# A change to a kernel

A Trainium2 kernel in raw Bass. Each change is traced through the code before it is run; then its result is given, and at the end why.

## The inputs

From the reference program:

~~~python
D_MODEL = 1024
BATCH = 1
SEQ = 512
DEPTH = 2
CHUNK = 64
MEM_LEN = 256
N_A_LAYERS = DEPTH // 2
N_B_LAYERS = DEPTH - N_A_LAYERS
MEM_HEADS = 4
MEM_HEAD_DIM = 64
MEM_W = MEM_HEADS * MEM_HEAD_DIM
MAIN_W = D_MODEL - MEM_W
CONV_W = MAIN_W
CONV_K = 3
DIFF_HEAD_DIM = 64
DIFF_HEADS = MAIN_W // (2 * DIFF_HEAD_DIM)
DIFF_QK = DIFF_HEADS * DIFF_HEAD_DIM
ROPE_DIM = DIFF_HEAD_DIM // 4
ROPE_THETA = 500000.0
D_FF = 4 * D_MODEL
Q_BLOCK = 128
EPS = 1e-6
SUBLN_EPS = 1e-5
DEPTH_2 = 1
D_MIX = D_MODEL
CONV_CH = D_MIX // 2
CONV_GROUPS = 8
CONV_WIDTH = 31
SB_HEADS = 8
SB_HEAD_DIM = 64
SB_WIDTH = SB_HEADS * SB_HEAD_DIM
D_FF_2 = int(math.ceil((8 * D_MODEL / 3) / 256) * 256)
IN_COLS = 2 * CONV_CH + 3 * SB_WIDTH
_drawn_inputs = setup_inputs
def setup_inputs(seed=0):
    out = dict(first_inputs(seed))
    for name, value in second_inputs(seed + 1).items():
        if name != "x":
            out[name + "_2"] = value
    return out
def setup_inputs(seed=0):
    import zlib
    import numpy as np
    out = dict(_drawn_inputs(seed))
    spreads = {}
    factors = {'norm_mlp': 3.811,
     'b_q_norm': 8.0,
     'b_subln': 45.368,
     'kv_norm': 5.144,
     'k_norm': 8.0,
     'mem_norm': 8.0,
     'mem_q_norm': 8.0,
     'mem_k_norm': 8.0,
     'conv_b_2': 22.424,
     'conv_ln_g_2': 117.511,
     'conv_ln_b_2': 200.0,
     'g_pre_mix_2': 8.0,
     'attn_norm_g_2': 64.0,
     'g_post_mix_2': 31.494,
     'g_pre_ffn_2': 24.734,
     'g_post_ffn_2': 34.996}
    for name, (base, spread) in spreads.items():
        noise = np.random.default_rng([zlib.crc32(name.encode()), seed]).standard_normal(out[name].shape)
        drawn = base * np.exp(spread * noise) if base else spread * noise
        out[name] = __import__('jax').numpy.asarray(drawn.astype(out[name].dtype))
    for name, factor in factors.items():
        out[name] = (out[name] * factor).astype(out[name].dtype)
    return out
~~~

## The kernel

This version passes the check below. Parts that the changes do not touch are left out, as marked.

~~~python
import itertools
import math
import numpy as np
import concourse.bass as bass
from concourse import mybir
ALU = mybir.AluOpType
ACT = mybir.ActivationFunctionType
AX = mybir.AxisListType
F32 = mybir.dt.float32
F32R = mybir.dt.float32r
BF16 = mybir.dt.bfloat16
T = 512
D = 1024
# ... lines 14 to 21 left out
def pack(inp):
# ... lines 23 to 41 left out
    put("pre_ffn", inp["g_pre_ffn_2"][0])
# ... lines 43 to 64 left out
    def wait_ge(self, sem, value):
        if value > self.met.get(sem.name, 0):
            self.e.wait_ge(sem, value)
            self.met[sem.name] = value
# ... lines 69 to 73 left out
def build(nc, cols, ins, out):
    sems = {}
    def S(name):
        if name not in sems:
            sems[name] = nc.alloc_semaphore(f"s_{name}")
        return sems[name]
# ... lines 80 to 93 left out
    X = sb([128, 4, D])
# ... lines 95 to 97 left out
    RAW = [sb([128, 1024]) for _ in range(N_RAW)]
    WH = [sb([128, 1024], F32R) for _ in range(N_SPLIT)]
    WL = [sb([128, 1024], F32R) for _ in range(N_SPLIT)]
# ... lines 101 to 152 left out
    for j in range(6):
        for c, c0 in enumerate((768, 1536, 0)):
# ... lines 155 to 161 left out
            CH["qb"] = chunk([(wq, 256, 128), (wq, 640, 384)], by(2), gain="mix1")
            CH["kb"] = chunk([(wkv, 256, 128), (wkv, 640, 128), (wkv, 1280, 256)], by(2), gain="kv")
            CH["qa"] = chunk([(wq, 0, 256), (wq, 384, 256)], by(2), gain="mix1")
            CH["ka"] = chunk([(wkv, 0, 256), (wkv, 384, 256)], by(2), gain="kv")
            CH["va"] = chunk([(wkv, 768, 512)], by(2), gain="kv")
            CH["o1", 0] = chunk([(wo, 0, 512)], [[6, 7], [4, 5]])
            CH["o1", 1] = chunk([(wo, 512, 512)], [[6, 7], [4, 5], [0, 1]])
            CH["o2", 0] = chunk([(wo, 0, 512)], [[0, 1], [2, 3]])
            CH["o2", 1] = chunk([(wo, 512, 512)], [[2, 3]])
        for g in range(4):
            for m in range(8):
                SL["up", l, 8 * g + m] = slab([(W["w_up"][l], (8 * g + m) * 128, 128)], 0, 8)
            for n in range(2):
                CH["down", l, g, n] = chunk([(W["w_down"][l][1024 * g:1024 * g + 1024, :], 512 * n, 512)], by(2))
    w2 = W["w_in_2"][0]
    IN_FIRST = ["g0", "v0", "g3", "v3", "g1", "v1", "g2", "v2", "q0", "k0", "q1", "k1"]
    IN_LATER = ["q2", "k2", "q3", "k3"]
    IN_COL = {"v": 0, "g": 512, "q": 1024, "k": 1536}
    def in_tile(x):
        SL["in", x] = slab([(w2, IN_COL[x[0]] + 128 * int(x[1]), 128)], 0, 8)
    for x in IN_FIRST:
        in_tile(x)
    CH["v2"] = chunk([(w2, 2048, 512)], by(2))
# ... lines 185 to 191 stand in the diff
    for g, f in enumerate(FG):
        for m in range(F0[g], F0[g] + f):
            SL["gt", m] = slab([(W["w_gate_2"][0], m * 128, 128)], 0, 8)
            SL["u2", m] = slab([(W["w_up_2"][0], m * 128, 128)], 0, 8)
        w = W["w_down_2"][0][F0[g] * 128:(F0[g] + f) * 128, :]
        if g < 2:
            CH["down2", g, 0] = chunk([(w, 0, 512)], by(2, f))
        DN = [(1, j) for j in range(f // 2)] if g < 2 else [(0, 0), (0, 1), (1, 0), (1, 1), (0, 2), (1, 2)]
        for n, j in DN:
            SL["down2", g, n, j] = slab([(w, 512 * n, 512)], 256 * j, 2)
    NSLAB = len(slabs)
    def raw_loads(i):
        return sum(len(slabs[j][0]) for j in range(i % N_RAW, i + 1, N_RAW))
    def tile_of(c, t):
        return (S("w_used"), c.last + 1) if t == c.tiles - 1 else (S("n_tile"), c.at + t + 1)
    JOB = {n: i for i, n in enumerate(("mem", "mix0", "mlp0", "mix1", "mlp1", "pre_mix", "pre_ffn"))}
    RES = {("wo", 0): 0, ("mlp", 0): 8, ("o1", 0): 40, ("o1", 1): 44, ("o2", 0): 48, ("o2", 1): 52, ("mlp", 1): 56}
    STAT = {n: i for i, n in enumerate(("mem", "mix0", "mlp0", "mix1", "mlp1", "pre_mix", "pre_ffn"))}
    SQN = {n: max(4 * i - 2, 0) for n, i in STAT.items()}
    def x_ready(job, t):
        if job == "mem":
            return S(f"memx{t}"), 16
# ... lines 214 to 220 stand in the diff
        return RS[:, 12 * STAT[job]:12 * STAT[job] + n]
    def rms(job, t=0, n=4):
        return RS[:, 12 * STAT[job] + 4 + t:12 * STAT[job] + 4 + t + n]
    def rms2(job, t=0, n=4):
        return RS[:, 12 * STAT[job] + 8 + t:12 * STAT[job] + 8 + t + n]
    def attention_steps(slots, u0, every, after=0):
        for u in range(8):
            s = u0 + every * u
            slots[s].append(("s", u))
            slots[s + after].append(("x", u))
            slots[s + after + 1].append(("t", u))
            slots[s + after + 2].append(("v", u))
            if u % 2 == 1:
                slots[s + after + 3].append(("o", u // 2))
    PLAN_A = [[] for _ in range(38)]
    PLAN_A[0] += [("na", "k", 0, 0), ("na", "k", 0, 1)]
    PLAN_A[1] += [("nb", "k", 0, 0), ("nb", "k", 0, 1), ("na", "q", 0), ("na", "q", 1)]
    PLAN_A[2] += [("kt", 0, 0), ("kt", 0, 1), ("nb", "q", 0), ("nb", "q", 1), ("na", "q", 2), ("na", "q", 3)]
    PLAN_A[3] += [("qt", 0), ("qt", 1), ("nb", "q", 2), ("nb", "q", 3)]
    PLAN_A[4] += [("qt", 2), ("qt", 3)]
    attention_steps(PLAN_A, 5, 3)
    PLAN_A[29] += [("na", "k", 1, 0), ("na", "k", 1, 1)]
# ... lines 243 to 247 left out
    PLAN_B = [[] for _ in range(len(PIECES) + 8)]
# ... lines 249 to 272 left out
    for s in range(30):
# ... lines 274 to 282 left out
        if s < 24:
            PLAN_B[p + 1].append(("X", s))
# ... lines 285 to 293 left out
    for t in range(4):
        PLAN_B[85 + t].append(("add", ("o1", 0), t))
        PLAN_B[97 + t].append(("add", ("o1", 1), t))
# ... lines 297 to 299 left out
    for n, x in enumerate(IN_FIRST):
# ... lines 301 to 357 left out
        for step in [s for slot in plan for s in slot]:
# ... lines 359 to 377 left out
    USE = {n: i for i, n in enumerate(
        ["mem", "mix0"] + [("A",) + k for k in A.head] + ["mlp0", "mix1"] + B_NORMS
        + ["mlp1", "pre_mix"] + PAIR_NORMS + [("post", 0, t) for t in range(4)] + ["pre_ffn"]
        + [("post", 1, t) for t in range(4)])}
    A.quad, A.after = {}, {}
    for i, a in enumerate(A.head):
        A.quad[a] = i % 2
        A.after[a] = USE[("A",) + list(A.head)[i - 2]] + 1 if i >= 2 else 0
# ... lines 386 to 391 left out
    KMh, KMl, VMh, VMl = zip(*[[top_take([128, 2, 256], F32R) for _ in range(4)] for _ in range(2)])
# ... lines 393 to 404 left out
    MT = [(lambda tk: (tk([128, 2, T]), tk([128, 2, T])))(region()) for _ in range(2)]
# ... lines 406 to 448 left out
    def values_of(g, kb):
        x, h, _ = heads_of(g)
# ... lines 451 to 489 left out
    TF = take([128, 4, D])
# ... lines 491 to 498 left out
        if kind == "tile":
            return in_done(step[1])
        if kind == "cv":
            return S("cv_ev"), step[1] + 1
        if kind == "pt":
            return S("pair_n"), step[1] + 1
        if kind == "ln_var":
            return S("rs_v"), USE["ln",] + 1
        return S("ln_dve"), 4 if kind == "ln_sub" else 8
    def strip_done(name, n, t):
        if t == 3:
            return S("w_used"), (SL["out", n, 3] if name == "out" else SL["down2", 2, n, 2]) + 1
        return S("o_tile" if name == "out" else "d_tile"), 2 * t + n + 1
    def sync_program(e):
        q = Lane(e)
        for t in range(2):
            e.dma_start(MEMX[:, t, :], ins["mem"][0, 128 * t:128 * t + 128, :]).then_inc(S(f"memx{t}"), 16)
        for i, (parts, kt, n, _, _) in enumerate(slabs):
            if i == 2:
                for t in range(4):
                    e.dma_start(X[:, t, :], ins["x"][0, 128 * t:128 * t + 128, :]).then_inc(S(f"x{t}"), 16)
            q.wait_ge(S("w_lo"), 2 * (i - N_RAW) + 2)
            dst = RAW[i % N_RAW][:, 0:kt * n].rearrange("p (k c) -> p k c", k=kt)
# ... lines 522 to 528 stand in the diff
        q = Lane(e)
        TTT = e.tensor_tensor
        for j in range(6):
            z = j % 2
            q.wait_ge(S("edge"), 1)
            q.wait_ge(S("gate"), 3 * j + 2)
            q.wait_ge(S("conv3"), 3 * (j - 1))
            TTT(U3[:, z, 2:T + 2], U1[:, z, :], U2[:, z, :], ALU.mult).then_inc(S("gate_u3"), 1)
            q.wait_ge(S("gate"), 3 * j + 3)
            q.wait_ge(S("conv3"), 3 * j + 3)
            TTT(G[:, z, :], G[:, z, :], Y[:, z, :], ALU.mult).then_inc(S("gate_out"), 1)
        def mlp(l):
            T1, T2 = MT[l]
            for m in range(32):
                z = m % 2
                q.wait_ge(S("relu"), 32 * l + m + 1)
                q.wait_ge(S("h_lo"), 32 * l + m - 1)
                TTT(T2[:, z, :], T1[:, z, :], T1[:, z, :], ALU.mult).then_inc(S("relu2"), 1)
        mlp(0)
        q.wait_ge(*x_ready("mix1", 3))
        e.dma_start(GQ[:, :], ins["b_q_norm"].broadcast_to([128, 64])).then_inc(S("lam_in"), 16)
        e.dma_start(GK[:, :], ins["k_norm"].rearrange("(a b) -> a b", a=1).broadcast_to([128, 64])).then_inc(
            S("lam_in"), 16)
# ... lines 552 to 556 left out
        for w, gain in (("Q", GQ), ("K", GK)):
            for j in range(2):
                g = gain[:, 8 * j:8 * j + 8].unsqueeze(1).broadcast_to([128, 4, 8])
                TTT(TC[w][:, :, j, :], con[:, :, 0, :], g, ALU.mult).then_inc(S("rope_t"), 1)
                TTT(TS[w][:, :, j, :], con[:, :, 1, :], g, ALU.mult).then_inc(S("rope_t"), 1)
        q.wait_ge(S("rope_t"), 8)
        def rope(buf, t):
# ... lines 564 to 576 left out
            TTT(tr, x, s, ALU.mult).then_inc(S("rope"), 1)
            q.wait_ge(S("rope"), 2 * n + 1)
            TTT(x, x, c, ALU.mult).then_inc(S("rope"), 1)
            q.wait_ge(S("rope"), 2 * n + 2)
            TTT(x1, x1, tr[:, :, 8:16], ALU.subtract).then_inc(S("roped"), 1)
            TTT(x2, x2, tr[:, :, 0:8], ALU.add).then_inc(S("roped"), 1)
        for slot in B.plan:
            for s in slot:
                if s[0] in ("na", "nb") and s[1:] in B.rope and (s[0] == "na") == (s[1][0] == "Q"):
                    rope(*s[1:])
                elif s[0] == "C":
# ... lines 588 to 590 left out
                    TTT(lo[:, :], OT[:, :], hi[:, :].bitcast(F32), ALU.subtract).then_inc(S("sub_lo"), 1)
        mlp(1)
        for step in PLAN_C:
            if step[0] == "tile" and step[1][0] == "g":
                j = GATES.index(step[1])
                q.wait_ge(S("sig"), j + 1)
                TTT(T4[:, j % 2, :], T4[:, j % 2, :], RB[:, :], ALU.mult).then_inc(S("sig_r"), 1)
            elif step[0] == "cv":
                taps = CV_GROUPS[step[1]]
                for part in ([k for k in taps if k < 16], [k for k in taps if k >= 16]):
                    if not part:
                        continue
                    n, k0 = len(part), part[0] % 16
                    q.wait_ge(S("w_used"), SL["in", "k3"] + 1)
                    q.wait_ge(S("cw"), 2)
                    if part[0] >= 16:
                        q.wait_ge(S("cv_used"), 1 + (part[-1] >= 26))
                    eye = IDENT.unsqueeze(1).broadcast_to([128, n, 128])
                    at = slice(part[0], part[-1] + 1)
                    for dst, w in ((DH, CWH[:, at].bitcast(F32)), (DL, CWL[:, at])):
                        TTT(dst[:, k0:k0 + n, :], eye, w.unsqueeze(2).broadcast_to([128, n, 128]), ALU.mult).then_inc(
                            S("diag"), 1)
        q.wait_ge(S("values"), 8)
# ... lines 614 to 628 stand in the diff
        at = {"slab": 0}
        def next_slab():
            i = at["slab"]
            at["slab"] += 1
            q.wait_ge(S("w_lo"), 2 * i + 2)
            return i, WH[i % N_SPLIT], WL[i % N_SPLIT]
        def mm3(ps, lh, ll, rh, rl, start, stop, skip=False):
            k = dict(skip_group_check=True) if skip else {}
            mm(ps, lh, rh, start=start, stop=False, **k)
            mm(ps, lh, rl, start=False, stop=False, **k)
            return mm(ps, ll, rh, start=False, stop=stop, **k)
        def no_step(*a):
            pass
        def tile_t(xh, xl, job, bank, free, turn=no_step, step=no_step):
            i, wh, wl = next_slab()
            for k in range(8):
                turn(k)
                q.wait_ge(S("turn_lo"), 8 * JOB[job] + k + 1)
                if k == 0:
                    free()
                m = mm3(banks[bank][:, :], wh[:, k * 128:k * 128 + 128], wl[:, k * 128:k * 128 + 128],
                        xh[:, k, :], xl[:, k, :], k == 0, k == 7)
                if k == 3:
                    step(0)
            m.then_inc(S("w_used"), 1)
            step(1)
        def tile_n(c, xh, xl, ready, b0, free, turn=no_step, step=no_step, behind=no_step, done=0):
            n, order = c.n, [k for ks in c.ks for k in ks]
            for j, ks in enumerate(c.ks):
                if j < done:
                    continue
                i, wh, wl = next_slab()
                for t in range(c.tiles):
                    a = slice(t * 128, t * 128 + 128)
                    for r, k in enumerate(ks):
                        turn(j, t, r)
                        ready(k)
                        if k == order[0]:
                            free(t)
                        m = mm3(banks[b0 + t][:, 0:n], xh[:, k, a], xl[:, k, a], wh[:, r * n:r * n + n],
                                wl[:, r * n:r * n + n], k == order[0], k == order[-1])
                    if t == c.tiles - 1:
                        m.then_inc(S("w_used"), 1)
                    elif k == order[-1]:
# ... lines 673 to 684 left out
        def turn_first(src, job, tiles=4):
# ... lines 686 to 688 left out
        def turn_next(src, job, k, tiles=4):
# ... lines 690 to 693 left out
        def turn_in_chunk(src, job, tiles=4):
# ... lines 695 to 760 left out
        for l in range(2):
            tile_n(CH["mem", l], Bh, Bl, turned("mem"), 2 * l, lambda t: None,
                   turn_in_chunk(MEMX, "mem", 2) if l == 0 else no_step)
            if l == 0:
                q.wait_ge(S("turn_lo"), 8 * JOB["mem"] + 8)
                turn_first(X, "mix0")
        tile_n(CH["qm"], Ah, Al, turned("mix0"), 0, lambda t: q.wait_ge(S("mem_v"), 4),
               lambda j, t, k: turn_next(X, "mix0", 4 + k) if j == 0 and t == 0 else None)
        q.wait_ge(S("turn_lo"), 8 * JOB["mix0"] + 8)
        spread(X, "mix0")
        def gate_step(n):
            def step(h):
                for s in A.plan[2 * n + h]:
                    mem_step(A, *s)
# ... lines 775 to 794 left out
        def mlp(l, behind=no_step):
# ... lines 796 to 798 left out
            turn_first(X, job)
# ... lines 800 to 806 left out
            for g in range(4):
                for m in range(8 * g, 8 * g + 8):
                    tile_t(Ah, Al, job, m % 4, lambda: free(m), turn_in_tile(X, job) if m == 0 else no_step)
# ... lines 810 to 819 left out
        def row_turn(t, half):
# ... lines 821 to 823 left out
            for k in range(4):
                i = e.transpose(banks[t][:, 128 * k:128 * k + 128], X[:, t, 512 * half + 128 * k:512 * half + 128 * k + 128],
# ... lines 826 to 835 left out
        def piece(c, j, t, ks):
            chunk = CH[c]
            if t == 0 and ks[0] == chunk.ks[j][0]:
                held[:] = next_slab()
            _, wh, wl = held
# ... lines 841 to 858 left out
            if k == chunk.ks[j][-1]:
                if t == 3:
                    m.then_inc(S("w_used"), 1)
# ... lines 862 to 948 left out
        for p, slot in enumerate(B.plan):
# ... lines 950 to 967 left out
        turn_first(X, "pre_mix")
# ... lines 969 to 973 left out
        def v2_slab(j):
            c = CH["v2"]
            _, wh, wl = next_slab()
            for t in range(4):
# ... lines 978 to 980 left out
                for r, k in enumerate(c.ks[j]):
                    w = slice(512 * r, 512 * r + 512)
                    m = mm3(banks[4 + t][:, :], Ah[:, k, a], Al[:, k, a], wh[:, w], wl[:, w], k == 0, k == 7)
                if t == 3:
                    m.then_inc(S("w_used"), 1)
# ... lines 986 to 1010 left out
        def between(u):
            z = u % 2
            for half, part in enumerate((SPh, SPl)):
# ... lines 1014 to 1043 left out
        def block_step(kind, *a):
# ... lines 1045 to 1047 left out
            if kind == "tile":
                n = IN_FIRST.index(a[0]) if a[0] in IN_FIRST else -1
                tile_t(Ah, Al, "pre_mix", n % 4 if n >= 0 else 7, lambda: in_free(n) if n >= 0 else None,
                       turn_in_tile(X, "pre_mix") if n == 0 else no_step)
                if n == 0:
                    q.wait_ge(S("turn_lo"), 8 * JOB["pre_mix"] + 8)
                    spread(X, "pre_mix")
# ... lines 1055 to 1095 left out
                    m = e.transpose(banks[7][:, 128 * t:128 * t + 128], LNR[:, t:t + 1].broadcast_to([128, 128]), IDENT)
                m.then_inc(S("ln_ps"), 1)
        def mixed_ready(k):
            if k < 4:
                q.wait_ge(S("mix_lo"), k + 1)
            else:
                q.wait_ge(S("pair_lo"), k - 3)
        def strip(w, ks, t, b, xh, xl, ready, first, last):
            _, wh, wl = w
            a = slice(128 * t, 128 * t + 128)
            for r, k in enumerate(ks):
                ready(k)
                c = slice(512 * r, 512 * r + 512)
                m = mm3(banks[b][:, :], xh[:, k, a], xl[:, k, a], wh[:, c], wl[:, c], first and r == 0,
                        last and r == len(ks) - 1)
            return m
        def out_strip(w, j, n, t):
            return strip(w, OUT_KS[j], t, 4 * n + t, M2h, M2l, mixed_ready, j == 0, j == 3)
        def out_first(tiles):
            if not held:
                held[:] = next_slab()
            for t in tiles:
                q.wait_ge(S("sb_exp"), 21 if t < 3 else 24)
# ... lines 1119 to 1141 stand in the diff
            turn(X, "pre_ffn", k, ts, ts[-1] == 3)
        def ffn_free(g, n):
            if n < 4 and g == 0:
                q.wait_ge(S("post_v"), 2 * n + 1)
            elif n < 4:
                q.wait_ge(S("f_ev" if g == 1 else "f_sum"), n + 1)
            else:
                q.wait_ge(S("gate2"), 2 * F0[g] + n - 3)
        for g, f in enumerate(FG):
            for n in range(2 * f):
                tile_t(Ah, Al, "pre_ffn", n % 4, lambda: ffn_free(g, n),
                       turn_in_tile(X, "pre_ffn") if g == 0 and n == 0 else no_step)
                if g == 0 and n == 0:
                    q.wait_ge(S("turn_lo"), 8 * JOB["pre_ffn"] + 8)
                    spread(X, "pre_ffn")
            def h2_ready(k):
                q.wait_ge(S("h2_lo"), F0[g] + k + 1)
            def down_free(t):
                q.wait_ge(S("gate2"), 2 * (F0[g] + f) - 4 + t + 1)
            def down_strip(w, j, n, t):
                if n == 0 and j == 0:
                    down_free(t)
                return strip(w, (2 * j, 2 * j + 1), t, 4 * n + t, Bh, Bl, h2_ready, j == 0 and (n == 0 or g == 0),
                             j == 2 and g == 2)
            if g < 2:
                tile_n(CH["down2", g, 0], Bh, Bl, h2_ready, 0, down_free)
# ... lines 1168 to 1179 stand in the diff
        at = {"hi": 0}
        e.dma_start(CON[:, :], ins["con"][:, 0:320]).then_inc(S("con"), 16)
        e.dma_start(COL[:, :], ins["pack"]).then_inc(S("col"), 16)
        e.dma_start(CT[:, :], ins["con"][:, 320:832]).then_inc(S("con2"), 16)
        e.preload_act_table_set("natural_log_exp_and_others")
        def weights(to):
            for i in range(at["hi"], min(to, NSLAB)):
                _, kt, n, gain, k0 = slabs[i]
                for h in range(2):
                    a = slice(h * kt * n // 2, (h + 1) * kt * n // 2)
                    q.wait_ge(S(f"w_raw{i % N_RAW}"), 16 * raw_loads(i))
                    q.wait_ge(S("w_used"), i - N_SPLIT + 1)
                    g = col(gain, k0 + h) if gain else 1.0
                    act(WH[i % N_SPLIT][:, a], RAW[i % N_RAW][:, a], ACT.Copy, scale=g).then_inc(S("w_hi"), 1)
# ... lines 1194 to 1201 stand in the diff
            u = USE[use]
            v, r, g = (SM[:, u % 4, 16 * j:16 * j + n] for j in range(3))
            q.wait_ge(S("rs_v"), u + 1)
            act(r, v, ACT.Ln).then_inc(S("rs_l"), 1)
            q.wait_ge(S("rs_l"), u + 1)
            act(g, r, ACT.Exp, scale=-0.5).then_inc(S("rs_e"), 1)
        def turn(job, dst, gain, k, tiles=4):
            q.wait_ge(S("turn_ps"), 8 * JOB[job] + k + 1)
            q.wait_ge(S("col"), 16)
            act(dst[:, k, 0:128 * tiles], banks[4 + k % 4][:, 0:128 * tiles], ACT.Copy, scale=col(gain, k)).then_inc(
                S("turn_hi"), 1)
        def spread(n):
            q.wait_ge(S("spread_ps"), n + 1)
            act(RB[:, :], banks[7][:, :], ACT.Copy).then_inc(S("spread"), 1)
        def mem_step(m, kind, *a):
            p, step = m.pre, (kind,) + a
            turns = banks[m.tb]
            if kind == "na":
                if a[0] == "k":
                    q.wait_ge(S("ks"), 2 * a[1] + a[2] + 1)
                    src = KS[:, a[1], a[2], :]
                else:
                    q.wait_ge(S("qs"), a[1] + 1)
# ... lines 1225 to 1261 left out
        for l in range(2):
            c = CH["mem", l]
            for j in range(4):
# ... lines 1265 to 1268 left out
                if l == 1:
                    square(X, "mix0", j)
# ... lines 1271 to 1287 left out
        def gate_hi(j):
            q.wait_ge(S("gate_out"), j + 1)
            q.wait_ge(S("w_used"), CH["mem", 1].last + 1)
# ... lines 1291 to 1306 left out
        def mlp(l):
            T1, T2 = MT[l]
            job = f"mlp{l}"
            for t in range(2):
                square(X, job, t)
# ... lines 1312 to 1316 left out
            for t in range(2, 4):
                square(X, job, t)
            def h_hi(m):
                q.wait_ge(S("relu2"), 32 * l + m + 1)
                before = CH["down", l, m // 8 - 1, 1] if m >= 8 else CH["wo", 0, 1] if l == 0 else CH["o2", 1]
                q.wait_ge(S("w_used"), before.last + 1)
                act(Bh[:, m % 8, :], T2[:, m % 2, :], ACT.Copy).then_inc(S("h_hi"), 1)
            for g in range(4):
                for m in range(8 * g, 8 * g + 8):
# ... lines 1326 to 1329 left out
                    q.wait_ge(S("w_used"), i + 1)
# ... lines 1331 to 1344 left out
        def unit_step(kind, *a):
# ... lines 1346 to 1348 left out
            if kind == "turn":
                row_turn(4 * a[1] + a[0])
                square(X, "mix1", a[0])
                if a[0] == 3:
                    rsqrt("mix1", 4)
            elif kind == "ev":
# ... lines 1355 to 1358 left out
                if c == "va":
                    q.wait_ge(S("w_used"), CH["va"].last + 1)
# ... lines 1361 to 1411 left out
            elif kind == "X":
# ... lines 1413 to 1443 left out
        for p, slot in enumerate(B.plan):
# ... lines 1445 to 1454 left out
        for t in range(2):
            square(X, "pre_mix", t)
        for k in range(4):
            turn("pre_mix", Ah, "pre_mix", k)
        for t in range(2, 4):
            square(X, "pre_mix", t)
# ... lines 1461 to 1465 left out
        def block_step(kind, *a):
# ... lines 1467 to 1537 left out
            elif kind == "pl":
                p = a[0]
                q.wait_ge(S("pair_n"), p + 1)
                q.wait_ge(S("w_used"), SL["in", "k3"] + 1)
                act(M2h[:, 4 + p, :], TN, ACT.Copy).then_inc(S("pair_hi"), 1)
            elif kind == "ln_sub":
                q.wait_ge(S("tap"), len(TAPS))
                q.wait_ge(S("cv_g"), 1)
                for j in range(4):
                    q.wait_ge(S("ln_dve"), j + 1)
                    act(GL[:, j, 0:T], CV[:, j, :], ACT.Square).then_inc(S("ln_act"), 1)
            elif kind == "ln_rs":
                rsqrt(("ln",), 4)
            elif kind == "silu":
                j = a[0]
                q.wait_ge(S("ln_dve"), j + 5)
                act(CV[:, j, :], CV[:, j, :], ACT.Silu, bias=col("lnb", j), scale=col("lng", j)).then_inc(S("ln_act"), 1)
                q.wait_ge(S("ln_act"), j + 5)
                q.wait_ge(S("cv_used"), len(CV_GROUPS))
                act(M2h[:, j, :], CV[:, j, :], ACT.Copy).then_inc(S("mix_hi"), 1)
                if j == 3:
                    e.preload_act_table_set("natural_log_exp_and_others")
        for step in PLAN_C:
            block_step(*step)
# ... lines 1562 to 1568 stand in the diff
            for n in range(2):
                q.wait_ge(*strip_done("out", n, t))
                f_square(0, n, t, banks[4 * n + t][:, :])
            rsqrt(("post", 0, t), 1)
        for t in range(2):
            square(X, "pre_ffn", t)
        for k in range(4):
            turn("pre_ffn", Ah, "pre_ffn", k)
        for t in range(2, 4):
            square(X, "pre_ffn", t)
        weights(SL["gt", 0] + 2)
        for k in range(4, 8):
            turn("pre_ffn", Ah, "pre_ffn", k)
        rsqrt("pre_ffn", 4)
        def h2_hi(g, m):
            q.wait_ge(S("gate2"), 2 * m + 2)
            q.wait_ge(S("w_used"), SL["gt", F0[g]])
            act(Bh[:, m - F0[g], :], T6[:, m % 2, :], ACT.Copy).then_inc(S("h2_hi"), 1)
        for g, f in enumerate(FG):
            for m in range(F0[g], F0[g] + f):
                weights(SL["gt", m] + 3)
                if m == 0:
                    spread(2)
                if m > F0[g]:
                    h2_hi(g, m - 1)
                q.wait_ge(S("gate2"), 2 * m + 1)
                act(T5[:, m % 2, :], T5[:, m % 2, :], ACT.Silu).then_inc(S("silu"), 1)
                weights(SL["u2", m] + 3)
            h2_hi(g, F0[g] + f - 1)
            if g == 2:
                e.preload_act_table_set("natural_log_exp_and_others")
            if g < 2:
                c = CH["down2", g, 0]
                for j in range(4):
                    weights(c.first + j + 3)
                if g == 0:
                    for t in range(4):
                        q.wait_ge(*tile_of(c, t))
                        act(F[:, t, :], banks[t][:, :], ACT.Copy).then_inc(S("f_ev"), 1)
                for j in range(4):
                    weights(c.last + 1 + j + 3)
            else:
                weights(NSLAB)
        for t in range(4):
            q.wait_ge(S("f_sum"), 4 + t + 1)
            f_square(1, 0, t, F[:, t, :])
            q.wait_ge(*strip_done("down2", 1, t))
# ... lines 1616 to 1625 stand in the diff
        tt, ts, stt = e.tensor_tensor, e.tensor_scalar, e.scalar_tensor_tensor
        at = {"lo": 0}
        def weights(to):
            for i in range(at["lo"], min(to, NSLAB)):
                _, kt, n, gain, k0 = slabs[i]
                for h in range(2):
                    a = slice(h * kt * n // 2, (h + 1) * kt * n // 2)
                    q.wait_ge(S("w_hi"), 2 * i + h + 1)
                    lo, raw, hi = WL[i % N_SPLIT][:, a], RAW[i % N_RAW][:, a], WH[i % N_SPLIT][:, a].bitcast(F32)
                    if gain:
                        stt(lo, raw, col(gain, k0 + h), hi, ALU.mult, ALU.subtract).then_inc(S("w_lo"), 1)
                    else:
                        tt(lo, raw, hi, ALU.subtract).then_inc(S("w_lo"), 1)
                at["lo"] = i + 1
        def rsqrt_a(use, src, n, scale, eps):
            u = USE[use]
            q.wait_ge(S("rs_n"), 3 * (u - 4) + 3)
            ts(SM[:, u % 4, 0:n], src, scale, eps, ALU.mult, ALU.add).then_inc(S("rs_v"), 1)
        def rsqrt_b(use, dst, n):
            u = USE[use]
            v, r, g = (SM[:, u % 4, 16 * j:16 * j + n] for j in range(3))
            q.wait_ge(S("rs_e"), u + 1)
            tt(r, g, g, ALU.mult).then_inc(S("rs_n"), 1)
# ... lines 1649 to 1651 left out
            stt(dst, r, 1.5, g, ALU.add, ALU.mult).then_inc(S("rs_n"), 1)
        def stats(job, n=4):
# ... lines 1654 to 1656 left out
        def turn(job, hi, lo, gain, k, tiles=4):
# ... lines 1658 to 1661 left out
        def mem_step(m, kind, *a):
            p, step = m.pre, (kind,) + a
            turns = banks[m.tb]
            if kind in ("na", "nb"):
# ... lines 1666 to 1668 left out
                if kind == "na":
                    q.wait_ge(S("head_sq"), h + 1)
                    e.tensor_reduce(st[:, 4:8], m.scratch[z], AX.X, ALU.add).then_inc(S("head_sum"), 1)
# ... lines 1672 to 1694 left out
            elif kind == "s":
# ... lines 1696 to 1698 left out
                for hh in range(2):
                    q.wait_ge(S(p + "logits"), 2 * u + hh + 1)
                    e.tensor_reduce(M[:, hh:hh + 1], banks[m.lb + hh][:, 0:256], AX.X, ALU.max).then_inc(S(p + "max"), 1)
# ... lines 1702 to 1765 left out
        for n in range(18):
# ... lines 1767 to 1771 left out
            q.wait_ge(S("w_used"), SL["gate", n] + 1)
# ... lines 1773 to 1782 left out
            if c == 2:
# ... lines 1784 to 1786 left out
                for k in (1, 2):
                    q.wait_ge(S("conv3"), 3 * j + k)
                    stt(Y[:, z, :], U3[:, z, k:k + T], col("conv3", 6 * k + j), Y[:, z, :], ALU.mult, ALU.add).then_inc(
# ... lines 1790 to 1794 left out
        def into_residual(c, n, base, job, behind=None):
            for j in range(len(c.kts)):
                weights(c.first + j + 3)
            for t in range(4):
                x = X[:, t, 512 * n:512 * n + 512]
# ... lines 1800 to 1802 left out
                if job is None:
                    tt(x, ps, x, ALU.add).then_inc(S("res"), 1)
                else:
                    q.wait_ge(S("rms2"), int(job[-1]) + 1)
                    stt(x, ps, rms2(job, t, 1), x, ALU.mult, ALU.add).then_inc(S("res"), 1)
# ... lines 1808 to 1850 left out
        for k in range(2):
# ... lines 1852 to 1854 left out
            e.tensor_reduce(LAM[:, 256 + k:257 + k], LAM[:, a], AX.X, ALU.add).then_inc(S("lam_s"), 1)
        def unit_step(kind, *a):
# ... lines 1857 to 1863 left out
            elif kind == "ev":
# ... lines 1865 to 1870 left out
                elif c == "qb" and t == 3:
# ... lines 1872 to 1874 left out
                    ts(LAM[:, 261:262], LAM[:, 260:261], LAM_INIT, -1.0, ALU.add, ALU.mult).then_inc(S("lam_d"), 1)
                    ts(LAM[:, 262:263], col("subln"), 1.0 - LAM_INIT, None, ALU.mult).then_inc(S("lam_d"), 1)
            elif kind == "na":
# ... lines 1878 to 1882 left out
                e.tensor_reduce(st, HSQB[:, 0:n, :], AX.X, ALU.add).then_inc(S("head_sum"), 1)
# ... lines 1884 to 1906 left out
            elif kind == "D":
# ... lines 1908 to 1913 left out
                if i < 2:
                    e.tensor_reduce(M[:, 0:2], banks[B.lb + i][:, 0:2 * nk].rearrange("p (w k) -> p w k", w=2), AX.X,
                                    ALU.max).then_inc(S("df_max"), 1)
                else:
                    for w in range(2):
                        e.tensor_reduce(M[:, w:w + 1], banks[B.lb + w][:, 0:nk], AX.X, ALU.max).then_inc(S("df_max"), 1)
                x, _, _ = heads_of(u // 4)
# ... lines 1921 to 1923 left out
            elif kind == "X":
# ... lines 1925 to 1931 left out
            elif kind == "M":
# ... lines 1933 to 1935 left out
                stt(E, E, B.MX[:, u % 4, 6:7], E2[:, u % 2, 0:128 * (u % 4 + 1)], ALU.mult, ALU.add).then_inc(S("df_c"), 1)
# ... lines 1937 to 1955 left out
            elif kind == "add":
                c, t = a
                add_out(c, t)
        def add_out(c, t):
            x = X[:, t, 512 * c[1]:512 * c[1] + 512]
# ... lines 1961 to 1964 left out
            tt(x, banks[t if c == ("o2", 1) else 4 + t][:, :], x, ALU.add).then_inc(S("res"), 1)
# ... lines 1966 to 1969 left out
        for p, slot in enumerate(B.plan):
# ... lines 1971 to 1994 left out
        done = 0
        def taps(n):
            nonlocal done
            for i in range(done, min(done + n, len(TAPS))):
                j, k = TAPS[i]
                done = i + 1
                q.wait_ge(S("glu"), GLU.index(j) + 1)
                q.wait_ge(S("tap"), i)
                if k == 0:
                    ts(CV[:, j, :], GL[:, j, 0:T], col("convw", j), col("convb", j), ALU.mult, ALU.add).then_inc(
                        S("tap"), 1)
                else:
                    stt(CV[:, j, :], GL[:, j, k:k + T], col("convw", 4 * k + j), CV[:, j, :], ALU.mult, ALU.add).then_inc(
                        S("tap"), 1)
        def tile_out(x):
            ps = banks[IN_FIRST.index(x) % 4 if x in IN_FIRST else 7][:, :]
            q.wait_ge(S("w_used"), SL["in", x] + 1)
# ... lines 2012 to 2027 left out
        def block_step(kind, *a):
# ... lines 2029 to 2048 left out
            elif kind == "sp":
                u = a[0]
                q.wait_ge(S("sb_l"), u + 1)
                for b in range(3):
                    o = slice(ZOF[b], ZOF[b] + ZN[b])
                    stt(LN_[:, o], banks[3 * (u % 2) + b][:, 0:ZN[b]], 0.0, LN_[:, o], ALU.max, ALU.add).then_inc(S("sp"), 1)
# ... lines 2055 to 2062 left out
            elif kind == "co" and a[0] > 0:
                q.wait_ge(S("cv_used"), a[0] + 1)
                q.wait_ge(S("cv_ev"), a[0])
                tt(CV[:, 3, :], banks[7][:, :], CV[:, 3, :], ALU.add).then_inc(S("cv_ev"), 1)
# ... lines 2067 to 2074 left out
                q.wait_ge(S("pair_t"), p + 1)
                q.wait_ge(S("pair_lo"), p)
                stt(TN, banks[7][:, :], col("attng", p), OSs[p % 2][:, :], ALU.mult, ALU.mult).then_inc(S("pair_n"), 1)
            elif kind == "pl":
                p = a[0]
                q.wait_ge(S("pair_hi"), p + 1)
                tt(M2l[:, 4 + p, :], TN, M2h[:, 4 + p, :].bitcast(F32), ALU.subtract).then_inc(S("pair_lo"), 1)
            elif kind == "ln_sub":
                q.wait_ge(S("ln_ps"), 1)
                for j in range(4):
                    stt(CV[:, j, :], banks[7][:, :], -1.0 / 512, CV[:, j, :], ALU.mult, ALU.add).then_inc(S("ln_dve"), 1)
            elif kind == "ln_var":
                q.wait_ge(S("ln_ps"), 2)
                rsqrt_a(("ln",), banks[7][:, 0:8:2], 4, 1.0 / 512, EPS)
            elif kind == "ln_rs":
                rsqrt_b(("ln",), LNR, 4)
            elif kind == "ln_mul":
                q.wait_ge(S("ln_ps"), 3)
                for j in range(4):
                    tt(CV[:, j, :], banks[7][:, :], CV[:, j, :], ALU.mult).then_inc(S("ln_dve"), 1)
            elif kind == "ll":
                j = a[0]
                q.wait_ge(S("mix_hi"), j + 1)
# ... lines 2098 to 2104 stand in the diff
            q.wait_ge(S("f_sq"), 8 * c + 2 * t + 2)
            if c == 0:
                tt(a, a, FS[:, 2 * t + 1:2 * t + 2], ALU.add).then_inc(S("post_s"), 1)
            else:
                stt(a, a, FS[:, 2 * t + 1:2 * t + 2], rms2("pre_ffn", t, 1), ALU.add, ALU.mult).then_inc(S("post_s"), 1)
            q.wait_ge(S("post_s"), t + 1 if c == 0 else POST_A[t])
            rsqrt_a(("post", c, t), a, 1, 1.0 / D, EPS)
        def post_b(c, t):
            b = FS[:, 8 + t:9 + t]
            rsqrt_b(("post", c, t), b, 1)
            q.wait_ge(S("rs_n"), 3 * USE["post", c, t] + 3)
            if c == 1:
                tt(b, b, rms("pre_ffn", t, 1), ALU.mult).then_inc(S("post_s"), 1)
                q.wait_ge(S("post_s"), POST_B[t])
# ... lines 2119 to 2126 stand in the diff
            o = slice(512 * h, 512 * h + 512)
            q.wait_ge(S("post_v"), 8 * c + 2 * t + h + 1)
            tt(X[:, t, o], TF[:, t, o], X[:, t, o], ALU.add).then_inc(S("post_dve"), 1)
        POST_A = [5, 7, 9, 11]
        POST_B = [6, 8, 10, 12]
        post_a(0, 0)
# ... lines 2133 to 2143 stand in the diff
        for k in range(4, 8):
            turn("pre_ffn", Ah, Al, "pre_ffn", k)
        stats("pre_ffn")
        q.wait_ge(S("rs_n"), 3 * USE["pre_ffn"] + 3)
        tt(rms2("pre_ffn"), rms("pre_ffn"), rms("pre_ffn"), ALU.mult).then_inc(S("rms2"), 1)
        def h2_lo(g, m):
            q.wait_ge(S("h2_hi"), m + 1)
            tt(Bl[:, m - F0[g], :], T6[:, m % 2, :], Bh[:, m - F0[g], :].bitcast(F32), ALU.subtract).then_inc(
                S("h2_lo"), 1)
        for g, f in enumerate(FG):
            for m in range(F0[g], F0[g] + f):
                z = m % 2
                weights(SL["gt", m] + 3)
                n = 2 * (m - F0[g])
                q.wait_ge(S("spread"), 3)
                q.wait_ge(S("w_used"), SL["gt", m] + 1)
                q.wait_ge(S("gate2"), 2 * m - 2)
                tt(T5[:, z, :], banks[n % 4][:, :], RB[:, :], ALU.mult).then_inc(S("gate2"), 1)
                if m > F0[g]:
                    h2_lo(g, m - 1)
                weights(SL["u2", m] + 3)
                q.wait_ge(S("w_used"), SL["u2", m] + 1)
                q.wait_ge(S("silu"), m + 1)
# ... lines 2167 to 2169 left out
            if g < 2:
                c = CH["down2", g, 0]
                for j in range(4):
                    weights(c.first + j + 3)
                if g == 1:
                    for t in range(4):
                        q.wait_ge(*tile_of(c, t))
                        q.wait_ge(S("f_ev"), t + 1)
                        tt(F[:, t, :], banks[t][:, :], F[:, t, :], ALU.add).then_inc(S("f_sum"), 1)
                for j in range(4):
                    weights(c.last + 1 + j + 3)
            else:
                weights(NSLAB)
        def last_sum(t):
            q.wait_ge(*strip_done("down2", 0, t))
            q.wait_ge(S("f_sum"), t + 1)
            tt(F[:, t, :], banks[t][:, :], F[:, t, :], ALU.add).then_inc(S("f_sum"), 1)
        last_sum(0)
        post_a(1, 0)
        last_sum(1)
        for t in range(4):
            post_b(1, t)
            post_mul(1, t, 0)
            post_add(1, t, 0)
# ... lines 2194 to 2202 stand in the diff
        block.scalar(scalar_program)
        block.gpsimd(gpsimd_program)
        block.sync(sync_program)
_W = ["w_kv", "a_w_in", "b_w_q", "w_mem_kv", "w_o", "w_up", "w_down", "w_in_2", "w_out_2", "w_gate_2", "w_up_2",
      "w_down_2", "x", "mem", "b_q_norm", "k_norm", "b_lam", "g_post_mix_2", "g_post_ffn_2"]
def kernel(**inputs):
    import concourse.bacc as _bacc
    from concourse.bass_utils import run_bass_kernel_spmd as _run
    nc = _bacc.Bacc("TRN2", target_bir_lowering=False, num_devices=1)
    host = {n: np.ascontiguousarray(inputs[n]) for n in _W}
    host["pack"] = pack({k: np.asarray(v) for k, v in inputs.items()})
    host["con"] = constants()
    arrays = {f"in_{n}": a for n, a in host.items()}
    ins = {n: nc.dram_tensor(f"in_{n}", a.shape, mybir.dt.from_np(a.dtype), kind="ExternalInput").ap()
           for n, a in host.items()}
    out = nc.dram_tensor("out_0", (1, T, D), F32, kind="ExternalOutput").ap()
    build(nc, dict(COLS), ins, out)
    r = _run(nc, [arrays], core_ids=[0])
    return r.results[0]["out_0"]
~~~

## The check

Each version is built for the chip and then run in the instruction-level simulator with its race detector on. The run must end, and the outputs must be finite and agree with the reference within bounds. A version can fail by a data race, a semaphore race, a deadlock, NaN or inf, wrong values, a read of memory that it has not written, or a refusal by the build. The simulator fills memory that was never written with NaN and refuses most reads of bytes that still belong to an earlier tile.

## Change 1, to the kernel above

~~~diff
--- before.py
+++ after.py
@@ -185,7 +185,8 @@
     for x in IN_LATER:
         in_tile(x)
     OUT_KS = [[4, 5], [6, 7], [0, 1], [2, 3]]
-    for n, j in [(n, j) for n in range(2) for j in range(3)] + [(0, 3), (1, 3)]:
+    OUT = [(0, 0), (0, 1), (0, 2), (1, 0), (1, 1), (1, 2), (0, 3), (1, 3)]
+    for n, j in OUT:
         SL["out", n, j] = slab([(W["w_out_2"][0], 512 * n, 512)], 128 * OUT_KS[j][0], 2)
     FG = (8, 8, 6)
     F0 = (0, 8, 16)
@@ -214,7 +215,7 @@
         if job == "mix0":
             return S(f"x{t}"), 16
         if job == "pre_ffn":
-            return (S("post_pool"), t + 1) if t < 3 else (S("post_dve"), 5)
+            return S("post_dve"), 2 * t + 2
         base = {"mlp0": 4, "mix1": 36, "mlp1": 52, "pre_mix": 84}[job]
         return S("res"), base + t + 1
     def sums(job, n=4):
@@ -522,7 +523,7 @@
             for src, c0, c in parts:
                 e.dma_start(dst[:, :, c0:c0 + c], src).then_inc(S(f"w_raw{i % N_RAW}"), 16)
         for t in range(4):
-            q.wait_ge(S("post_dve"), 5 + t + 1)
+            q.wait_ge(S("post_dve"), 8 + 2 * t + 1)
             e.dma_start(out[0, 128 * t:128 * t + 128, 0:512], X[:, t, 0:512]).then_inc(S("stored"), 16)
         q.wait_ge(S("stored"), 16 * 8)
     def gpsimd_program(e):
@@ -614,15 +615,8 @@
         q.wait_ge(S("mix_lo"), 4)
         q.wait_ge(S("pair_lo"), 4)
         e.dma_start(GP[:, :], ins["g_post_mix_2"].broadcast_to([128, D])).then_inc(S("gp"), 16)
-        def post(c):
-            for t in range(3):
-                q.wait_ge(S("post_v"), 8 * c + 2 * t + 2)
-                TTT(X[:, t, 512:1024], TF[:, t, 512:1024], X[:, t, 512:1024], ALU.add).then_inc(S("post_pool"), 1)
-        post(0)
-        q.wait_ge(S("post_dve"), 5)
         q.wait_ge(S("post_v"), 8)
         e.dma_start(GP[:, :], ins["g_post_ffn_2"].broadcast_to([128, D])).then_inc(S("gp"), 16)
-        post(1)
     def tensor_program(e):
         q = Lane(e)
         mm = e.matmul
@@ -1119,23 +1113,26 @@
                 m = out_strip(held, 0, 0, t)
                 if t == 3:
                     m.then_inc(S("w_used"), 1)
-        def last_strips(step, done):
-            w = [next_slab(), next_slab()]
+        def last_strips(order, step, done):
+            w = [next_slab() for _ in order]
             for t in range(4):
-                for n in range(2):
-                    m = step(w[n], n, t)
-                    m.then_inc(S("w_used") if t == 3 else S(done), 1)
+                for i, (n, j) in enumerate(order):
+                    m = step(w[i], j, n, t)
+                    if t == 3:
+                        m.then_inc(S("w_used"), 1)
+                    elif i > 0:
+                        m.then_inc(S(done), 1)
         held.clear()
         for step in PLAN_C:
             block_step(*step)
         q.wait_ge(S("pair_n"), 4)
         q.wait_ge(S("keep"), 8)
-        for n, j in ((0, 1), (0, 2), (1, 0), (1, 1), (1, 2)):
+        for n, j in OUT[1:5]:
             w = next_slab()
             for t in range(4):
                 m = out_strip(w, j, n, t)
             m.then_inc(S("w_used"), 1)
-        last_strips(lambda w, n, t: out_strip(w, 3, n, t), "o_tile")
+        last_strips(OUT[5:], out_strip, "o_tile")
         for k, ts in ((0, (0, 1, 2)), (1, (0, 1, 2)), (2, (0, 1, 2)), (0, (3,)), (1, (3,)), (2, (3,)), (3, (0, 1, 2, 3))):
             if k == 3:
                 q.wait_ge(S("post_v"), 8)
@@ -1168,12 +1165,12 @@
             if g == 0:
                 q.wait_ge(S("turn_lo"), 8 * JOB["pre_ffn"] + 8)
                 q.wait_ge(S("spread"), 3)
-            for n, j in ((1, 0), (1, 1), (1, 2), (1, 3)) if g < 2 else ((0, 0), (0, 1), (1, 0), (1, 1)):
+            for n, j in ((1, 0), (1, 1), (1, 2), (1, 3)) if g < 2 else DN[:3]:
                 w = next_slab()
                 for t in range(4):
                     m = down_strip(w, j, n, t)
                 m.then_inc(S("w_used"), 1)
-        last_strips(lambda w, n, t: down_strip(w, 2, n, t), "d_tile")
+        last_strips(DN[3:], down_strip, "d_tile")
     def scalar_program(e):
         q = Lane(e)
         act = e.activation
@@ -1194,8 +1191,6 @@
                 at["hi"] = i + 1
         def square(src, job, t):
             q.wait_ge(*x_ready(job, t))
-            if job == "pre_ffn":
-                q.wait_ge(S("post_dve"), min(t + 1 + (t == 3), 5))
             q.wait_ge(S("sq"), SQN[job] + t)
             act(SQ[:, :], src[:, t, :], ACT.Square, accum_out=sums(job)[:, t:t + 1]).then_inc(S("sq"), 1)
         def rsqrt(use, n):
@@ -1562,7 +1557,7 @@
         def f_square(c, n, t, src):
             q.wait_ge(S("f_sq"), 8 * c + 2 * t + n)
             act(SQ[:, 0:512], src, ACT.Square, accum_out=FS[:, 2 * t + n:2 * t + n + 1]).then_inc(S("f_sq"), 1)
-        for i in range(6):
+        for i in range(5):
             weights(SL["out", 0, 0] + i + 3)
         q.wait_ge(S("pair_lo"), 4)
         for t in range(4):
@@ -1616,10 +1611,7 @@
             f_square(1, 1, t, banks[4 + t][:, :])
             rsqrt(("post", 1, t), 1)
         for t in range(4):
-            if t < 3:
-                q.wait_ge(S("post_pool"), 3 + t + 1)
-            else:
-                q.wait_ge(S("post_dve"), 10)
+            q.wait_ge(S("post_dve"), 8 + 2 * t + 2)
             e.dma_start(out[0, 128 * t:128 * t + 128, 512:1024], X[:, t, 512:1024]).then_inc(S("stored"), 16)
     def vector_program(e):
         q = Lane(e)
@@ -2098,7 +2090,7 @@
                 tt(M2l[:, j, :], CV[:, j, :], M2h[:, j, :].bitcast(F32), ALU.subtract).then_inc(S("mix_lo"), 1)
         for step in PLAN_C:
             block_step(*step)
-        for i in range(6):
+        for i in range(5):
             weights(SL["out", 0, 0] + i + 3)
         def post_a(c, t):
             a = FS[:, 2 * t:2 * t + 1]
@@ -2119,8 +2111,6 @@
         def post_mul(c, t, h):
             o = slice(512 * h, 512 * h + 512)
             q.wait_ge(S("gp"), 16 * c + 16)
-            if c == 1:
-                q.wait_ge(S("post_pool"), min(t + 1, 3))
             src = F[:, t, :] if c == 1 and h == 0 else banks[4 * h + t][:, :]
             stt(TF[:, t, o], src, FS[:, 8 + t:9 + t], GP[:, o], ALU.mult, ALU.mult).then_inc(S("post_v"), 1)
         def post_add(c, t, h):
@@ -2133,11 +2123,11 @@
         for t in range(4):
             post_b(0, t)
             post_mul(0, t, 0)
+            post_mul(0, t, 1)
             if t < 3:
                 post_a(0, t + 1)
-            post_add(0, t, 0)
-            post_mul(0, t, 1)
-        post_add(0, 3, 1)
+            for h in range(2):
+                post_add(0, t, h)
         for k in range(4):
             turn("pre_ffn", Ah, Al, "pre_ffn", k)
         weights(SL["gt", 0] + 2)
@@ -2194,9 +2184,9 @@
             if t < 3:
                 post_a(1, t + 1)
             post_mul(1, t, 1)
+            post_add(1, t, 1)
             if t < 2:
                 last_sum(t + 2)
-        post_add(1, 3, 1)
     with nc.Block() as block:
         block.tensor(tensor_program)
         block.vector(vector_program)
~~~

### Trace

1. The diff in order.
- `OUT` replaces the comprehension that ordered the `w_out_2` slabs.
- `x_ready("pre_ffn", t)` becomes `post_dve >= 2t+2`.
- The sync stores of columns 0:512 wait on `post_dve` at `8 + 2t + 1`.
- The gpsimd `post` adds on `X[:, t, 512:1024]` go, and with them `post_pool` and the `post_dve` 5 wait.
- `last_strips` takes an order of (n, j) pairs and holds one slab for each. The out pass uses `OUT[1:5]` and `OUT[5:]`; the down pass uses `DN[:3]` and `DN[3:]`.
- `square` loses its extra `post_dve` wait.
- The scalar and vector weight loops before the post stage go from `range(6)` to `range(5)`.
- The scalar stores of 512:1024 wait on `post_dve` at `8+2t+2`.
- `post_mul` loses its `post_pool` wait.
- The vector loops now do both halves' adds.

2. Slab order. The old comprehension gives (0,0),(0,1),(0,2),(1,0),(1,1),(1,2),(0,3),(1,3). `OUT` is the same list. With B = `SL["out", 0, 0]`, the slabs are B..B+7, and (1,3) is B+7. `gt 0` is B+8, since its loop follows at once in the printed code. DMA order and RAW slots do not change.

3. `post_dve` counts. Pass 0: for each t, `for h in range(2): post_add(0, t, h)`, so row t is finished at 2t+2: 2, 4, 6, 8. `x_ready` asks for exactly those. Pass 1: `post_add(1,t,0)` reaches 8+2t+1 and `post_add(1,t,1)` reaches 8+2t+2. For t = 0 these are 9 and 10; for t = 3, 15 and 16. The sync store waits for 9, 11, 13, 15 and the scalar store for 10, 12, 14, 16. All agree, and each awaited value covers the half it stores. Vector is the only printed incrementer.

4. Removed `post_pool` waits. Who else touched `TF` and the upper half of X? Gpsimd read TF, and now Vector does. `post_mul(1,t,h)` overwrites TF after `post_add(0,t,h)` on the same engine, many instructions earlier; between the two Vector passes `q.wait_ge(S("rs_n"), 3 * USE["pre_ffn"] + 3)`, a wait on its own later compute, which covers TF's reader. For the fresh values, `q.wait_ge(S("post_v"), 8c+2t+h+1)` stands before each add: `post_mul(0,0,0)` makes 1, `post_mul(0,0,1)` makes 2, and the adds wait for 1 and 2. `post_v` after row t is 2t+2, as before, so `ffn_free`'s `2n+1` still covers the read of bank n. The printed `post_v` 8 wait still guards the `GP` reload on gpsimd, and `gp` 32 guards its reader.

5. Does `square`'s dropped wait leave a gap? `q.wait_ge(*x_ready(job, t))` now covers both halves of row t, since 2t+2 is the second add. Closed there.

6. `post_s` numbering. Pass 0 calls `post_a` four times: 1..4. Pass 1 runs a0=5, b0=6, a1=7, b1=8, a2=9, b2=10, a3=11, b3=12, matching `POST_A` and `POST_B`. The new placing of `post_a(0, t+1)` after both muls does not alter this.

7. `last_strips` arguments. `step(w[i], j, n, t)` meets `out_strip(w, j, n, t)` and `down_strip(w, j, n, t)`. Signalling: for t < 3, (1,2) is i = 0 and is silent, (0,3) adds one and (1,3) adds one. For t = 0 `o_tile` is 1, 2; for t = 2 it is 5, 6. `strip_done` asks `2*t + n + 1`, the same numbers. At t = 3 the three strips raise `w_used` to B+6, B+7, B+8; `strip_done` asks `SL["out", n, 3] + 1`, which is B+7 and B+8. Agreement.

8. Accumulation. Bank 4+t gets j = 0, 1 in `OUT[1:5]`, then 2 and 3 in order; `start` is at j == 0 and `stop` at j == 3. Bank t gets 0, 1, 2, then 3. Correct. For down, `DN` at the end of build holds the g = 2 list: `DN[:3]` = (0,0),(0,1),(1,0) and `DN[3:]` = (1,1),(0,2),(1,2), in slab order. `down_free` still runs at n = 0, j = 0. Consistent.

9. Which slabs must exist when `last_strips` starts? `w = [next_slab() for _ in order]` calls `next_slab` three times before any strip. For the out pass the slabs are B+5, B+6, B+7, and the last call executes `q.wait_ge(S("w_lo"), 2 * i + 2)` with i = B+7, so it needs `w_lo >= 2B+16`.

10. Who produces it? Scalar: `for i in range(5): weights(SL["out", 0, 0] + i + 3)`. The bound of `weights(to)` is exclusive: i = 0 covers up to B+2, i = 2 up to B+4, i = 4 gives `to` = B+7, covering up to B+6. The old loop's i = 5 gave B+8 and covered B+7. Vector's loop has the same bound, so `w_lo` stops at 2(B+7) = 2B+14.

11. Could a later call supply slab B+7? On Scalar the next `weights` is `weights(SL["gt", 0] + 2)`. Before it come `q.wait_ge(*strip_done("out", n, t))`, first with n = 0, t = 0: `o_tile >= 1`. Only the (0,3) and (1,3) strips inside `last_strips` raise `o_tile`, and TensorE is still stopped in the list of `next_slab` calls. On Vector the next `weights` is also after `post_a(0, 0)`, which waits for `f_sq` 2, produced by Scalar's `f_square`. So TensorE waits for `w_lo` of B+7, Vector waits for `f_sq`, Scalar waits for `o_tile`: a cycle.

12. Could an earlier call have converted B+7? The `weights` calls within `PLAN_C` are in left-out lines, as is `N_SPLIT`. The conversion of B+7 waits `w_used >= B+8-N_SPLIT`. During PLAN_C the tensor program uses only B among the out slabs, through `out_first`, so such an early conversion would need at least seven split buffers, or a call late enough in `PLAN_C` to wait there for the tensor's out strips. The lookahead of three throughout, and a passing loop that starts at B+3 and climbs to B+8, point to neither.

13. The down pass: both converters call `weights(NSLAB)`, so all three held slabs arrive provided that three split buffers exist; the size is not printed. It is not reached anyway.

14. Weighing. Semaphore counts, accumulation order and the moved adds hold. The one fault is that three slabs are taken up front while the conversion loops stop one short. It does not depend on schedule: TensorE stops at B+7's `w_lo`, Scalar at `o_tile` 1, Vector at `f_sq` 2. The forecast is a deadlock at the start of the final out strips.

Verdict before the run: it deadlocks (chance of passing: 4 in 100).

### Result

The version deadlocked.

~~~text
DeadlockException: Deadlock detected!
simulate(): machine quiescent with 47 timeline(s) still parked — deadlock:
  core 0 I-12518: parked on SemWait { wait: SyncWait { sync_type: semaphore, id: 225, ant_name: Some("s_f_sq"), wait_mode: sem_ge_imm, wait_value: Some(2), wait_reg: None }, receive_overhead_ns: 7 }
  core 0 I-15384: parked on SemWait { wait: SyncWait { sync_type: semaphore, id: 174, ant_name: Some("s_o_tile"), wait_mode: sem_ge_imm, wait_value: Some(1), wait_reg: None }, receive_overhead_ns: 8 }
  core 0 I-16266: parked on SemWait { wait: SyncWait { sync_type: semaphore, id: 176, ant_name: Some("s_post_v"), wait_mode: sem_ge_imm, wait_value: Some(8), wait_reg: None }, receive_overhead_ns: 8 }
  core 0 I-16738: parked on SemWait { wait: SyncWait { sync_type: semaphore, id: 104, ant_name: Some("s_w_lo"), wait_mode: sem_ge_imm, wait_value: Some(440), wait_reg: None }, receive_overhead_ns: 0 }
[cut]
~~~

## Trying a fix

Steps 9 to 11 found this fault: `w_lo` 440 is TensorE's wait for slab 219 (B+7, so B = 212), `o_tile` 1 Scalar's, `f_sq` 2 Vector's. `post_v` 8 is gpsimd's and follows from these. Both loops must convert B+7; lazy slab taking would still stop at (1,3).

~~~diff
--- before.py
+++ after.py
@@ -1558,5 +1558,5 @@
             q.wait_ge(S("f_sq"), 8 * c + 2 * t + n)
             act(SQ[:, 0:512], src, ACT.Square, accum_out=FS[:, 2 * t + n:2 * t + n + 1]).then_inc(S("f_sq"), 1)
-        for i in range(5):
+        for i in range(6):
             weights(SL["out", 0, 0] + i + 3)
         q.wait_ge(S("pair_lo"), 4)
@@ -2091,5 +2091,5 @@
         for step in PLAN_C:
             block_step(*step)
-        for i in range(5):
+        for i in range(6):
             weights(SL["out", 0, 0] + i + 3)
         def post_a(c, t):
~~~

With `to` = B+8 both converters reach B+7 before their first wait on the strips, and `w_lo` reaches 440. Three slabs are now held together: with `N_SPLIT` of at least 3, B+7 waits for at most `w_used` B+5, which B+4 supplies before `last_strips`. An unprinted size of 2 would deadlock again. The down pass needs the same three buffers; its counts and the moved adds agree, so that size is the main risk. Chance of passing: 87 in 100.

The patched version passed the check.

The pass shows that lengthening both loops is enough; that both are needed follows from the code, since Vector raises `w_lo` only after Scalar's `w_hi`. Neither hunk ran alone, and the patched version was not run on a chip. The patch cures the fault, gives up only the shortened loops and adds no wait beyond those of the restored conversions. "`w_lo` 440 is TensorE's wait" is not settled: sync's `q.wait_ge(S("w_lo"), 2 * (i - N_RAW) + 2)` also asks 440. B = 212 stands. The pass rules out the feared `N_SPLIT` of 2.

## Why change 1 failed

Every slab that TensorE must take before it can raise a signal must be converted by calls that do not wait, directly or through another engine, for that signal. This holds for each such signal and not only for the first. The rule comes from `next_slab`'s wait and from where the converters next call `weights`. The original kernel also took B+7 up front, and its `range(6)` loops protected it. On a chip the same waits could never be met, so it would hang too (not run).

The trace in hindsight. The forecast of a deadlock was right, and steps 9 to 11 decided it. Step 14 couples the fault to three slabs taken up front; the short loop suffices, since the earlier two-slab form also took B+7 before its first strip. Step 12 rested on left-out lines and the unprinted `N_SPLIT`; the parked wait for 440 settles that no earlier call converted slab 219. Step 13 left open whether three slabs can be held; the patched version keeps `last_strips(OUT[5:], ...)` and `last_strips(DN[3:], ...)`, so they can. The closures on `post_dve`, `post_v`, `TF` and the accumulation order fit that pass in the simulator.

To carry over. When a change shortens a weight-conversion loop or regroups the slabs a consumer takes up front, compare the exclusive bound of the last conversion call with the highest slab that must be taken before any signal that stands ahead of the next conversion call on either converter.
